# A change to a kernel

A Trainium2 kernel in raw Bass. Each change is traced through the code before it is run; then its result is given, and at the end why.

## The inputs

From the reference program:

~~~python
D_MODEL = 2048
BATCH = 1
SEQ = 256
DEPTH = 1
MEM_LEN = 256
MEM_HEADS = 4
MEM_HEAD_DIM = D_MODEL // MEM_HEADS
BLOCK_Q = 128
SB_HEADS = 8
SB_HEAD_DIM = D_MODEL // 16
SB_WIDTH = SB_HEADS * SB_HEAD_DIM
DIFF_HEADS = 8
DIFF_V_DIM = D_MODEL // 16
DIFF_QK_DIM = DIFF_V_DIM // 2
DIFF_Q_WIDTH = DIFF_HEADS * 2 * DIFF_QK_DIM
DIFF_WIDTH = DIFF_HEADS * DIFF_V_DIM
MIX_WIDTH = SB_WIDTH + DIFF_WIDTH
IN_SPLITS = (SB_WIDTH, SB_WIDTH, SB_WIDTH, DIFF_Q_WIDTH, DIFF_Q_WIDTH, DIFF_WIDTH)
IN_WIDTH = sum(IN_SPLITS)
ROPE_DIM = DIFF_QK_DIM // 4
ROPE_THETA = 500000.0
PEER_HEADS = 8
N_KEYS = 128
N_EXPERTS = N_KEYS * N_KEYS
PEER_TOPK = 16
PEER_QUERY_DIM = 256
PEER_HALF = PEER_QUERY_DIM // 2
PEER_TOKEN_BLOCK = 128
LN_EPS = 1e-5
RMS_EPS = 1e-6
DEEPNORM_ALPHA = (2 * DEPTH) ** 0.25
DEEPNORM_BETA = (8 * DEPTH) ** -0.25
kernel_name = "hybrid_stickbreak_diffattn_peer_deepnorm"
_drawn_inputs = setup_inputs
def setup_inputs(seed: int = 0) -> dict:
    key = jax.random.key(seed)
    ks = jax.random.split(key, 24)
    f32 = jnp.float32
    beta = DEEPNORM_BETA
    nrm = lambda k, shape: jax.random.normal(k, shape, dtype=f32)
    col_scale = jnp.concatenate([jnp.ones((2 * SB_WIDTH,), f32), beta * jnp.ones((SB_WIDTH,), f32),
                                 jnp.ones((2 * DIFF_Q_WIDTH,), f32), beta * jnp.ones((DIFF_WIDTH,), f32)])
    mkv_scale = jnp.concatenate([jnp.ones((D_MODEL,), f32), beta * jnp.ones((D_MODEL,), f32)])
    return {
        "x": nrm(ks[0], (BATCH, SEQ, D_MODEL)),
        "mem": nrm(ks[1], (BATCH, MEM_LEN, D_MODEL)),
        "w_in": nrm(ks[2], (DEPTH, D_MODEL, IN_WIDTH)) * (D_MODEL ** -0.5) * col_scale,
        "sb_norm_gain": 1.0 + 0.02 * nrm(ks[3], (DEPTH, SB_HEADS, SB_HEAD_DIM)),
        "df_lambda": 0.1 * nrm(ks[4], (DEPTH, 4, DIFF_QK_DIM)),
        "df_subln_gain": 1.0 + 0.02 * nrm(ks[5], (DEPTH, DIFF_V_DIM)),
        "w_o": nrm(ks[6], (DEPTH, MIX_WIDTH, D_MODEL)) * (MIX_WIDTH ** -0.5) * beta,
        "ln1_gain": 1.0 + 0.02 * nrm(ks[7], (DEPTH, D_MODEL)),
        "ln1_bias": 0.02 * nrm(ks[8], (DEPTH, D_MODEL)),
        "w_mq": nrm(ks[9], (DEPTH, D_MODEL, D_MODEL)) * (D_MODEL ** -0.5),
        "w_mkv": nrm(ks[10], (DEPTH, D_MODEL, 2 * D_MODEL)) * (D_MODEL ** -0.5) * mkv_scale,
        "w_mo": nrm(ks[11], (DEPTH, D_MODEL, D_MODEL)) * (D_MODEL ** -0.5) * beta,
        "ln2_gain": 1.0 + 0.02 * nrm(ks[12], (DEPTH, D_MODEL)),
        "ln2_bias": 0.02 * nrm(ks[13], (DEPTH, D_MODEL)),
        "w_pq": nrm(ks[14], (DEPTH, D_MODEL, PEER_HEADS * PEER_QUERY_DIM)) * (D_MODEL ** -0.5),
        "peer_sub_keys": nrm(ks[15], (DEPTH, 2, N_KEYS, PEER_HALF)) * (PEER_HALF ** -0.5),
        "peer_u": nrm(ks[16], (DEPTH, N_EXPERTS, D_MODEL)) * (D_MODEL ** -0.5),
        "peer_v": nrm(ks[17], (DEPTH, N_EXPERTS, D_MODEL)) * beta,
        "ln3_gain": 1.0 + 0.02 * nrm(ks[18], (DEPTH, D_MODEL)),
        "ln3_bias": 0.02 * nrm(ks[19], (DEPTH, D_MODEL)),
    }
def setup_inputs(seed=0):
    import zlib
    import numpy as np
    out = dict(_drawn_inputs(seed))
    spreads = {}
    factors = {'df_lambda': 3.234,
     'ln3_gain': 23.036,
     'ln3_bias': 23.541,
     'df_subln_gain': 2.676,
     'sb_norm_gain': 2.927}
    for name, (base, spread) in spreads.items():
        noise = np.random.default_rng([zlib.crc32(name.encode()), seed]).standard_normal(out[name].shape)
        drawn = base * np.exp(spread * noise) if base else spread * noise
        out[name] = __import__('jax').numpy.asarray(drawn.astype(out[name].dtype))
    for name, factor in factors.items():
        out[name] = (out[name] * factor).astype(out[name].dtype)
    return out
~~~

## The kernel

This version passes the check below. Parts that the changes do not touch are left out, as marked.

~~~python
import math
from contextlib import ExitStack
import concourse.bass as bass
from concourse import mybir
F32 = mybir.dt.float32
F32R = mybir.dt.float32r
U32 = mybir.dt.uint32
ALU = mybir.AluOpType
ACT = mybir.ActivationFunctionType
AX_X = mybir.AxisListType.X
P = 128
BANK = 512
NEG_BIG = -1.0e30
NEG_MAX = -3.0e38
ROPE_THETA = 500000.0
LAMBDA_INIT = 0.8 - 0.6 * math.exp(-0.3 * 0)
LN_EPS, RMS_EPS = 1e-5, 1e-6
ALPHA = 2.0 ** 0.25
class Steps:
    def __init__(self, eng, sem):
        self.eng, self.sem, self.base, self.n = eng, sem, 0, 0
    def did(self, ins):
        ins.then_inc(self.sem, 1)
        self.n += 1
    def wait(self, but=0):
        self.eng.wait_ge(self.sem, self.base + self.n - but)
    def enter(self, i, per):
        self.start, self.per = self.base + self.n, per
        self.base, self.n = self.start + i * per, 0
    def leave(self, times):
        assert self.n == self.per, (self.n, self.per)
        self.base, self.n = self.start + times * self.per, 0
def layer_program(nc, x, mem, w_in, sb_gain, df_lambda, df_gain, w_o, ln1_g, ln1_b, w_mq, w_mkv,
                  w_mo, ln2_g, ln2_b, w_pq, sub_keys, peer_u, peer_v, ln3_g, ln3_b, rope, out):
    D = x.shape[2]
    NT = x.shape[1] // P
    T = NT * P
    KB = D // P
    SK = 2
    NS = KB // SK
    NP = D // BANK
    SBH, DH = sb_gain.shape[1], sb_gain.shape[2]
    SBW = SBH * DH
    QD = df_lambda.shape[2]
    ROT = rope.shape[1] // 2
    PH = w_pq.shape[2] // (2 * P)
    NKEY = sub_keys.shape[2]
    TOPK = 16
    MH = 4
    MB = KB // MH
    SB_SCALE, DF_SCALE, M_SCALE = DH ** -0.5, QD ** -0.5, (D // MH) ** -0.5
    assert (P, T, KB, NP) == (DH, 2 * P, 16, 4) and NKEY == P and PH == SBH == 8
    x_rows = x[0].rearrange("(t p) n -> p t n", p=P)
    mem_rows = mem[0].rearrange("(t p) n -> p t n", p=P)
    out_rows = out[0].rearrange("(t p) n -> p t n", p=P)
    gates_dram = nc.dram_tensor("gates_scratch", (P * P * T,), F32, kind="Internal").ap()
    x2_dram = nc.dram_tensor("x2_scratch", (P, NT * D), F32, kind="Internal").ap()
    gates_by_one = gates_dram.rearrange("(e one) -> e one", one=1)
    gates_by_expert = gates_dram.rearrange("(e t) -> e t", t=T)
    with ExitStack() as ctx:
        def sb(name, cols, dt=F32):
            return ctx.enter_context(nc.sbuf_tensor(name, [P, cols], dt))
        def sem(name):
            return ctx.enter_context(nc.semaphore(name))
        RC = NT * D
        RAW, SPLIT = 8, 4
        SC = SK * BANK
        base = -(-nc.sbuf_base // 32) * 32
        TEMPS = 5632
        arena = sb("arena", 7 * RC + (RAW + 2 * SPLIT) * SC + TEMPS)
        def at(name, col, cols, dt=F32):
            return nc.alloc_sbuf_tensor_at(name, [P, cols], dt, offset=base + 4 * col)
        RING = (RAW + 2 * SPLIT) * SC
        HOME = {0: RING, 2: RING + RC, 4: RING + 2 * RC, 6: RING + 3 * RC, 1: RING + 4 * RC, 3: RING + 5 * RC,
                5: RING + 6 * RC}
        TA = RING + 7 * RC
        r0, r1, r2, r3, r4, r5, r6 = [at(f"region{n}", HOME[n], RC) for n in range(7)]
        p0, p1, p3, p4 = [at(f"parts{n}", HOME[n], RC, F32R) for n in (0, 1, 3, 4)]
        ring = at("weight_ring", 0, RING)
        ta = at("temps", TA, TEMPS)
        ta_parts = at("temp_parts", TA, TEMPS, F32R)
        split_ring = at("split_ring", RAW * SC, 2 * SPLIT * SC, F32R)
        def blocks(r):
            return r[:, :].rearrange("p (k t) -> p k t", k=KB)
        def rows(r):
            return r[:, :].rearrange("p (t n) -> p t n", t=NT)
        def parts(hi, lo):
            return [[r[:, k * T:(k + 1) * T] for k in range(KB)] for r in (hi, lo)]
        def mixed_rest(k):
            kind, b, hh = k // SBH, k % SBH // 2, k % 2
            c = kind * D + hh * SBW + b * T
            return p3[:, c:c + T]
        xT = memT = parts(p0, p4)
        mixedT = [parts(p1, p3)[0], [mixed_rest(k) for k in range(KB)]]
        x1T = coT = x2T = parts(p1, p3)
        mixed_lo = p3[:, :].rearrange("p (m h n) -> p m h n", m=2, h=2)
        cqT = blocks(r0)
        sb_v, df_v = rows(r2)[:, :, 0:SBW], rows(r2)[:, :, SBW:D]
        z1 = rows(r0)
        x1 = rows(r2)
        df_qk = rows(r3)
        gain_b, bias_b = r4[:, 0:D], r4[:, D:2 * D]
        x_in, mkT, x2 = rows(r5), blocks(r5), rows(r5)
        mem_in, mv, key_scores = rows(r6), rows(r6), rows(r6)
        def slots(r, n, first=0):
            return [r[:, (first + s) * SC:(first + s + 1) * SC] for s in range(n)]
        raw, w_hi, w_lo = slots(ring, RAW), slots(split_ring, SPLIT), slots(split_ring, SPLIT, SPLIT)
        UW = KB // 2 * P
        US = 3
        UNITS = 2 * NKEY
        NATIVE = 2 * 3 * NT * PH
        u_raw = [at(f"u_raw{s}", HOME[5] + s * UW, UW) for s in range(US)]
        u_t = [at(f"u_turned{s}", HOME[5] + (US + s) * UW, UW) for s in range(US)]
        u_lo = [at(f"u_lo{s}", HOME[5] + (US + s) * UW, UW, F32R) for s in range(US)]
        u_hi = [at(f"u_hi{s}", HOME[5] + (2 * US + s) * UW, UW, F32R) for s in range(US)]
        xw = r0
        E = at("experts", 0, NKEY * T)
        HALF, QTR = D // 2, D // 4
        v_raw = [r5[:, s * HALF:(s + 1) * HALF] for s in range(4)]
        v_hi, v_lo = [[p3[:, (4 * n + s) * QTR:(4 * n + s + 1) * QTR] for s in range(4)] for n in range(2)]
        e_hi, e_lo = [[ta_parts[:, 4096 + (2 * n + s) * T:4096 + (2 * n + s + 1) * T] for s in range(2)]
                      for n in range(2)]
        g_ring = [ta[:, 5120 + s * T:5120 + (s + 1) * T] for s in range(2)]
        gain3_b, bias3_b = ta[:, 0:D], ta[:, D:2 * D]
        x2_back = rows(r1)
        def by_mixed(a):
            return a.rearrange("p (h k q s) -> p h k q s", h=2, q=4, s=32)
        def mixed_parts(q):
            return [(slice((2 * q + n) * T, (2 * q + n + 1) * T), 2 * (q % 2) + n) for n in range(2)]
        y_out = rows(r0)
        ident = sb("ident", P)
        before = sb("before", P)
        neg_after = sb("neg_after", P)
        neg_ones = sb("neg_ones", P)
        causal = sb("causal", T)
        rope_cs = sb("rope_cs", NT * 2 * ROT)
        sbg = sb("sbg", SBW)
        dfg = sb("dfg", DH)
        keysT = sb("keysT", 2 * NKEY)
        iota = sb("iota", TOPK)
        small = sb("small", 128)
# ... lines 142 to 146 left out
        HR = ROT // 2
        k_st = ta[:, 0:512]
        df_st = ta[:, 512:1536].rearrange("p (t q c) -> p t q c", t=NT, q=2)
        ZC = 3 * P
# ... lines 151 to 184 left out
        ps = ctx.enter_context(nc.psum_tensor("ps", [P, 8, BANK], F32))
        def bank(b, n=1):
            return ps[:, b:b + n, :].rearrange("p b c -> p (b c)")
# ... lines 188 to 200 left out
        s_ready, stick_ready = sem("s_ready"), sem("stick_ready")
        smax_ready, p_ready, wexp_in, wexp_out = sem("smax_ready"), sem("p_ready"), sem("wexp_in"), sem("wexp_out")
        w_ready, pw_ready = sem("w_ready"), sem("pw_ready")
        o_ready, pT_ready, pT_copied = sem("o_ready"), sem("pT_ready"), sem("pT_copied")
        ss_ready, ms_ready, rms_ready, o_normed = sem("ss_ready"), sem("ms_ready"), sem("rms_ready"), sem("o_normed")
        do_ready, oT_ready, oT_hi, oT_copied = sem("do_ready"), sem("oT_ready"), sem("oT_hi"), sem("oT_copied")
        z_landed, gb_landed = sem("z_landed"), sem("gb_landed")
        var_ready, rstd_ready, x_ready = sem("var_ready"), sem("rstd_ready"), sem("x_ready")
        cs_ready, cmax_ready, cp_ready, cn_ready = sem("cs_ready"), sem("cmax_ready"), sem("cp_ready"), sem("cn_ready")
        cT_ready, cT_copied = sem("cT_ready"), sem("cT_copied")
        co_ready, co_hi, co_copied = sem("co_ready"), sem("co_hi"), sem("co_copied")
        keys_landed, keysT_ready, keysT_copied = sem("keys_landed"), sem("keysT_ready"), sem("keysT_copied")
        ks_ready, ks_copied = sem("ks_ready"), sem("ks_copied")
        spilled, x2_landed = sem("spilled"), sem("x2_landed")
        zeros_set, zeroed, g_added = sem("zeros_set"), sem("zeroed"), sem("g_added")
        top_ready, gexp_ready, gate_ready = sem("top_ready"), sem("gexp_ready"), sem("gate_ready")
        u_landed = [sem(f"u_landed{s}") for s in range(US)]
        u_turned, u_hi_ready, u_lo_ready, u_used = sem("u_turned"), sem("u_hi_ready"), sem("u_lo_ready"), sem("u_used")
        gelu_ready = sem("gelu_ready")
        g_landed, e_scaled = [sem(f"g_landed{s}") for s in range(2)], sem("e_scaled")
        v_landed = [sem(f"v_landed{s}") for s in range(4)]
        e_hi_ready, e_lo_ready, v_hi_ready, v_lo_ready = sem("e_hi_ready"), sem("e_lo_ready"), sem("v_hi_ready"), sem("v_lo_ready")
        v_used = sem("v_used")
        waited = sem("waited")
        y_ready, y_stored = sem("y_ready"), sem("y_stored")
        PS = 2 * NS
        IN_PAIRS = w_in.shape[2] // (2 * BANK)
        MKV0 = IN_PAIRS
        WO0 = MKV0 + w_mkv.shape[2] // (2 * BANK)
        MQ0 = WO0 + NP // 2
        MO0 = MQ0 + NP // 2
        PQ0 = MO0 + NP // 2
        BODIES = SBH // 2
        CREDIT = 2
        HELD = 3
        QUERY_LOADS = PQ0 * (PS // RAW)
        block = ctx.enter_context(nc.Block())
        @block.sync
        def _(sp):
            def load_x(qs):
                for q in qs:
                    cols = slice(q * BANK, (q + 1) * BANK)
                    sp.dma_start(x_in[:, :, cols], x_rows[:, :, cols]).then_inc(x_landed[q], 16)
            def load_pair(w, i, pair, first=False):
                for j in range(PS):
                    if not (first and j < RAW):
                        sp.wait_ge(lo_ready, pair * PS + (j + 1 - RAW))
                    cols = w[0][:, bass.ds(i * 2 * BANK + (j // NS) * BANK, BANK)]
                    src = cols.rearrange("(s k p) n -> s p k n", s=NS, p=P)[j % NS]
                    dst = raw[j % RAW].rearrange("p (k n) -> p k n", k=SK)
                    sp.dma_start(dst, src).then_inc(w_landed[j % RAW], 16)
                    if first and j == 1:
                        load_x(range(2, NP))
            load_x(range(2))
# ... lines 255 to 261 left out
            def load_query_weights(pair, js):
                rows_of = w_pq[0].rearrange("(m q k s) n -> m q s k n", m=2, q=4, k=KB // 2)
                for j in js:
                    sp.wait_ge(lo_ready, (PQ0 + pair) * PS + (j + 1 - RAW))
                    m, k = j % NS // 4, SK * (j % 4)
                    cols = slice((2 * pair + j // NS) * BANK, (2 * pair + j // NS + 1) * BANK)
                    for q in range(4):
                        dst = raw[j % RAW][32 * q:32 * q + 32, :].rearrange("p (k n) -> p k n", k=SK)
                        sp.dma_start(dst, rows_of[m][q][:, k:k + SK, cols]).then_inc(w_landed[j % RAW], 16)
# ... lines 271 to 274 left out
            load_query_weights(1, range(PS))
            def load_u(i, h, slot):
                src = peer_u[0][bass.ds(i * P, P), h * (D // 2):(h + 1) * (D // 2)]
                src = src.rearrange("(c r) (q x) -> q r c x", c=4, q=4)
                for q in range(4):
                    dst = u_raw[slot][32 * q:32 * q + 32, :].rearrange("p (c x) -> p c x", c=4)
                    sp.dma_start(dst, src[q]).then_inc(u_landed[slot], 16)
            sp.wait_ge(spilled, 16)
            sp.wait_ge(turned, 32)
            for u in range(US):
                load_u(u // 2, u % 2, u)
            for u in range(US, 8):
                sp.wait_ge(u_turned, u - US + 1)
                load_u(u // 2, u % 2, u % US)
            with sp.Fori(0, (UNITS - 8) // 6 - 0) as n:
                for k in range(6):
                    u = 8 + k
                    sp.wait_ge(u_turned, n * 6 + (u - US + 1))
                    load_u(n * 3 + u // 2, u % 2, u % US)
            for u in range(8 + (UNITS - 8) // 6 * 6, UNITS):
                sp.wait_ge(u_turned, u - US + 1)
                load_u(u // 2, u % 2, u % US)
            def load_gates(i, b):
                sp.dma_start(g_ring[b], gates_by_expert[bass.ds(i * P, P), :]).then_inc(g_landed[b], 16)
            def load_v(i, b, first=False):
                for n in range(2):
                    if first:
                        sp.wait_ge(u_turned, UNITS)
                        if 2 * b + n == 3:
                            sp.wait_ge(u_used, UNITS)
                    else:
                        sp.wait_ge(v_lo_ready, i * 4 + (2 * n + 2 - 8))
                    sp.dma_start(v_raw[2 * b + n], peer_v[0][bass.ds(i * NKEY, NKEY), n * HALF:(n + 1) * HALF])\
                        .then_inc(v_landed[2 * b + n], 16)
# ... lines 309 to 311 left out
            for b in range(2):
                load_v(b, b, first=True)
            sp.wait_ge(u_used, UNITS)
            for t in range(NT):
                for c in range(8):
# ... lines 317 to 330 left out
        def _(pe):
            def turn(src, group, nth):
                if nth >= 4:
                    pe.wait_ge(turned_taken, nth - 3)
                for k in (2 * group, 2 * group + 1):
                    for t in range(NT):
                        c = (k % 2) * T + t * P
                        m = nc.tensor.transpose(ps[:, 4 + nth % 4, c:c + P], src[:, t, k * P:(k + 1) * P], ident[:, :])
                m.then_inc(turned, 1)
# ... lines 340 to 365 left out
            def panel(kind, s, pair, acts):
                slices(kind, range(s * NS, (s + 1) * NS), pair, acts, s, 1)
            def section(kind, first_pair, pairs, acts):
                with pe.Fori(first_pair, first_pair + pairs) as pair:
                    for s in range(2):
                        panel(kind, s, pair, acts)
            def rest_of_pair(pair, acts):
                slices("cols", range(4, NS), pair, acts, 0, 1)
                panel("cols", 1, pair, acts)
# ... lines 375 to 391 left out
            def attention_body(b, kind):
# ... lines 393 to 395 left out
                for hh in range(2):
# ... lines 397 to 399 left out
                    nc.tensor.matmul(ps[:, 2 + hh, T:ZC], k_st[:, hh * T + P:(hh + 1) * T], r1[:, bass.ds(q0 + P, P)],
                                     start=True, stop=True).then_inc(z_ready, 1)
                pe.wait_ge(df_staged, b + 1)
                pe.wait_ge(pT_copied, b * 2 + CREDIT)
# ... lines 404 to 421 left out
                for hh in range(2):
# ... lines 423 to 425 left out
                    nc.tensor.matmul(ps[:, 2 + hh, P:T], neg_ones[:, :], sp_z[hh][:, T:ZC], start=False, stop=True,
                                     skip_group_check=True).then_inc(stick_ready, 1)
                slices(kind, range(4, 8), pair, memT, 0, 0)
                for hh in range(2):
# ... lines 430 to 470 left out
            def turn_norm(src, nth, first_chunk, pair, acts, chunks):
                for g in range(8):
                    if g % chunks == 0:
                        pe.wait_ge(x_ready, first_chunk + g // 2 + chunks // 2)
                    turn(src, g, nth + g)
                    if g in (3, 7):
                        pe.wait_ge(turned_lo_ready, nth - 16 + g // 2 + 1)
                        slices("cols", range(g // 2 - 1, g // 2 + 1), pair, acts, 0, 1)
                pe.wait_ge(turned_taken, nth + 8)
                pe.wait_ge(turned_lo_ready, nth - 8)
# ... lines 481 to 497 left out
            for g in range(KB // 2):
# ... lines 499 to 507 left out
                m.then_inc(co_ready, 1)
            pe.wait_ge(co_copied, KB // 2)
            section("rows", MO0, NP // 2, coT)
            pe.wait_ge(keys_landed, 16)
# ... lines 512 to 514 left out
            pe.wait_ge(keysT_copied, 1)
            turn_norm(x2, 24, 4, PQ0, x2T, 4)
            def key_products(pair, s):
                pe.wait_ge(proj_taken, pair * 2 + s + 1 + CREDIT)
                pe.wait_ge(ks_copied, pair * 2 + s - 2 * PQ0 + CREDIT - 1)
                for t in range(NT):
                    for n in range(4):
                        m = nc.tensor.matmul(ps[:, 4 + 2 * s + t, n * P:(n + 1) * P], pq_st[s][:, n, t * P:(t + 1) * P],
                                             keysT[:, (n % 2) * NKEY:(n % 2 + 1) * NKEY], start=True, stop=True)
                m.then_inc(ks_ready, 1)
            for pair in range(PQ0, PQ0 + NP // 2):
                slices("cols", range(4 if pair == PQ0 else 0, NS), pair, x2T, 0, 1)
                slices("cols", range(8, 10), pair, x2T, 1, 1)
                key_products(pair, 0)
                slices("cols", range(10, 16), pair, x2T, 1, 1)
                key_products(pair, 1)
            def native_unit(i, h, slot, b):
                pe.wait_ge(u_turned, i * 2 + (h + 1))
                for k in range(KB // 2):
                    kk = h * (KB // 2) + k
                    m = nc.tensor.matmul(ps[:, b, 0:T], u_t[slot][:, k * P:(k + 1) * P], xw[:, kk * T:(kk + 1) * T],
                                         start=kk == 0, stop=kk == KB - 1)
                m.then_inc(u_used, 1)
            def split_unit(i, h, slot, b):
                pe.wait_ge(u_lo_ready, i * 2 + (h + 1 - NATIVE))
                for k in range(KB // 2):
                    kk = h * (KB // 2) + k
                    c = slice(k * P, (k + 1) * P)
                    for n, (u, x) in enumerate(((u_hi[slot], x2T[0]), (u_hi[slot], x2T[1]), (u_lo[slot], x2T[0]))):
                        m = nc.tensor.matmul(ps[:, b, 0:T], u[:, c], x[kk], start=kk == 0 and n == 0,
                                             stop=kk == KB - 1 and n == 2)
                m.then_inc(u_used, 1)
            def expert_block(unit_kind, i, b):
                pe.wait_ge(gelu_ready, i + 1)
                for h in range(2):
                    unit_kind(i, h, (2 * b + h) % US, b)
            with pe.Fori(0, NATIVE // 6) as n:
                for b in range(3):
                    expert_block(native_unit, n * 3 + b, b)
            with pe.Fori(0, (UNITS - NATIVE) // 6) as n:
                for b in range(3):
                    expert_block(split_unit, n * 3 + (NATIVE // 2 + b), b)
            for i in range(NKEY - NKEY % 3, NKEY):
                expert_block(split_unit, i, i % 3)
            def products(t, q, b, first=False):
                c = slice(t * P, (t + 1) * P)
                for n, (e, v) in enumerate(((e_hi[b], v_hi[q]), (e_hi[b], v_lo[q]), (e_lo[b], v_hi[q]))):
                    m = nc.tensor.matmul(ps[:, 4 * t + q, :], e[:, c], v, start=first and n == 0, stop=False,
                                         skip_group_check=True)
                return m
            def last_block(i, b):
                pe.wait_ge(e_lo_ready, i + 1)
                for t in range(NT):
                    for q in range(4):
                        if t == 0:
                            pe.wait_ge(v_lo_ready, i * 4 + (q + 1))
                        m = products(t, q, b)
                    m.then_inc(v_used, 2)
            def mix_block(i, b, first=False):
                for q in range(4):
                    if q == 0:
                        pe.wait_ge(e_lo_ready, i + 1)
                    pe.wait_ge(v_lo_ready, i * 4 + (q + 1))
                    for t in range(NT):
                        m = products(t, q, b, first)
                    m.then_inc(v_used, 1)
            pe.wait_ge(gelu_ready, NKEY + HELD)
            for b in range(2):
                mix_block(b, b, first=b == 0)
# ... lines 584 to 589 left out
        def _(act):
# ... lines 591 to 601 left out
            def copy_turned(dst, nth, groups):
                for g in groups:
                    act.wait_ge(turned, nth + g + 1)
                    nc.scalar.activation(dst[:, g * 2 * T:(g + 1) * 2 * T], ps[:, 4 + (nth + g) % 4, :],
                                         ACT.Copy).then_inc(turned_hi, 1)
            def copy_turned_whole(dst, nth, whole_of):
                for g in range(8):
                    act.wait_ge(turned, nth + g + 1)
                    nc.scalar.activation(dst[:, g * 2 * T:(g + 1) * 2 * T], ps[:, 4 + g % 4, :], ACT.Copy)\
                        .then_inc(turned_hi, 1)
                    if whole_of is whole and g >= 4:
                        act.wait_ge(turned_lo_ready, g - 3)
                    nc.scalar.activation(whole_of[g % len(whole_of)], ps[:, 4 + g % 4, :], ACT.Copy)\
                        .then_inc(turned_taken, 1)
            def split_hi(pair, js, start=False):
                for j in js:
                    nth = pair * (PS // RAW) + j // RAW + 1
                    if isinstance(pair, int) and nth > QUERY_LOADS:
                        act.wait_ge(w_landed[j % RAW], QUERY_LOADS * 16 + (nth - QUERY_LOADS) * 64)
                    else:
                        act.wait_ge(w_landed[j % RAW], nth * 16)
                    if not start:
                        act.wait_ge(w_used, pair * PS + (j + 1 - SPLIT))
                    nc.scalar.activation(w_hi[j % SPLIT], raw[j % RAW], ACT.Copy).then_inc(hi_ready, 1)
            def take(kind, dst, col, pair, s, b0):
                act.wait_ge(w_used, pair * PS + (s + 1) * NS)
                if kind == "rows":
                    nc.scalar.activation(dst[:, :, bass.ds(col, BANK)], ps[:, b0:b0 + 2, :],
                                         ACT.Copy).then_inc(proj_taken, 1)
                else:
                    nc.scalar.activation(dst[:, bass.ds(col, 2 * BANK)], bank(b0, 2), ACT.Copy).then_inc(proj_taken, 1)
            def split_pair(pair, take_panel=lambda s: None):
                for s in range(2):
                    split_hi(pair, range(4 + 8 * s, 11 + 8 * s))
                    take_panel(s)
                    split_hi(pair, [11 + 8 * s])
            def section(kind, dst, first_pair, pairs, width=BANK):
                with act.Fori(0, pairs) as i:
                    split_pair(i + first_pair,
                               lambda s: take(kind, dst, (i * 2 + s) * width, i + first_pair, s, 2 * s))
# ... lines 642 to 651 left out
            def attention_body(b, kind):
                for hh in range(2):
                    act.wait_ge(dfT_ready, b * 2 + hh + 1)
                    nc.scalar.activation(dfT[hh], ps[:, 4 + hh, :], ACT.Copy).then_inc(dfT_copied, 1)
                pair = b + MKV0
                for hh in range(2):
# ... lines 658 to 687 left out
                for hh in range(2):
                    act.wait_ge(pT_ready, b * 2 + hh + 1)
                    nc.scalar.activation(pT[hh], ps[:, 4 + hh, 0:ZC], ACT.Copy).then_inc(pT_copied, 1)
                split_hi(pair, range(12, 16))
                act.wait_ge(do_ready, b + 1)
# ... lines 693 to 696 left out
                act.wait_ge(oT_ready, b * 2 + 1)
                nc.scalar.activation(p1[:, bass.ds(b * 2 * T, 2 * T)], ps[:, 2, :], ACT.Copy).then_inc(oT_hi, 1)
                split_hi(pair, range(16, 19))
                take(kind, dst, i * 2 * width + width, pair, 1, 0)
                split_hi(pair, [19])
                act.wait_ge(oT_ready, b * 2 + 2)
                nc.scalar.activation(p1[:, bass.ds(b * 2 * T + SBH * T, 2 * T)], ps[:, 7, :],
                                     ACT.Copy).then_inc(oT_hi, 1)
            act.preload_act_table_set("natural_log_exp_and_others")
            for first, kind in ((0, "cols"), (BODIES // 2, "rows")):
# ... lines 707 to 721 left out
            for h in range(MH):
                act.wait_ge(cT_ready, h + 1)
                nc.scalar.activation(c_pT[:, h, :, :], ps[:, h, :].rearrange("p (m q) -> p m q", m=NT),
                                     ACT.Copy).then_inc(cT_copied, 1)
            for g in range(KB // 2):
                act.wait_ge(co_ready, g + 1)
# ... lines 728 to 731 left out
            act.wait_ge(keysT_ready, 1)
            nc.scalar.activation(keysT[:, :], ps[:, 7, 0:2 * NKEY], ACT.Copy).then_inc(keysT_copied, 1)
            copy_turned_whole(p1, 24, [xw[:, g * 2 * T:(g + 1) * 2 * T] for g in range(8)])
            def gates(n):
                act.wait_ge(top_ready, n + 1)
                nc.scalar.activation(top, top, ACT.Exp, bias=ntop, accum_out=gsum).then_inc(gexp_ready, 1)
            for i in range(NP // 2):
                def take_scores(s):
                    act.wait_ge(ks_ready, i * 2 + s + 1)
                    nc.scalar.activation(key_scores[:, :, bass.ds((i * 2 + s) * BANK, BANK)],
                                         ps[:, 4 + 2 * s:6 + 2 * s, :], ACT.Copy).then_inc(ks_copied, 1)
                def take_queries(s):
                    act.wait_ge(w_used, (PQ0 + i) * PS + (s + 1) * NS)
                    if s == 0:
                        act.wait_ge(ks_copied, i * 2 + CREDIT)
                    nc.scalar.activation(pq_st[s].rearrange("p b t -> p (b t)"), bank(2 * s, 2),
                                         ACT.Copy).then_inc(proj_taken, 1)
                if i == 0:
                    split_hi(PQ0, range(4, 11))
                    take_queries(0)
                    split_hi(PQ0, [11])
                    take_scores(0)
                    split_hi(PQ0, range(12, 16))
                    split_hi(PQ0, range(16, 19))
                    take_queries(1)
                    split_hi(PQ0, [19])
                    take_scores(1)
                    split_hi(PQ0, range(20, 24))
                else:
                    split_hi(PQ0 + i, range(8, 11))
                    take_queries(0)
                    split_hi(PQ0 + i, [11])
                    take_scores(0)
                    split_hi(PQ0 + i, range(12, 16))
                    take_queries(1)
                    take_scores(1)
            def take_hidden(i, b):
                act.wait_ge(u_used, i * 2 + 2)
                nc.scalar.activation(E[:, bass.ds(i * T, T)], ps[:, b, 0:T], ACT.Gelu).then_inc(gelu_ready, 1)
            def unit_hi(u, slot):
                act.wait_ge(u_turned, u + 1)
                nc.scalar.activation(u_hi[slot][:, :], u_t[slot][:, :], ACT.Copy).then_inc(u_hi_ready, 1)
            act.preload_act_table_set("gelu_and_others")
            with act.Fori(0, NT * PH - 1) as n:
                for b in range(3):
                    take_hidden(n * 3 + b, b)
                    if b == 1:
                        gates(n)
            i = NATIVE // 2 - 3
            take_hidden(i, 0)
            unit_hi(NATIVE, 0)
            take_hidden(i + 1, 1)
            gates(NT * PH - 1)
            unit_hi(NATIVE + 1, 1)
            unit_hi(NATIVE + 2, 2)
            take_hidden(i + 2, 2)
            act.preload_act_table_set("gelu_and_others")
            with act.Fori(0, (UNITS - NATIVE) // 6) as n:
                for b in range(3):
                    for h in range(2):
                        unit_hi(n * 6 + (NATIVE + 3 + 2 * b + h), (2 * b + h) % US)
                    take_hidden(n * 3 + (NATIVE // 2 + b), b)
            unit_hi(UNITS - 1, (UNITS - 1) % US)
            for i in range(NKEY - NKEY % 3, NKEY):
                take_hidden(i, i % 3)
            def expert_parts(i, b, first=False):
                act.wait_ge(e_scaled, i + 1)
                if not first:
                    act.wait_ge(v_used, i * 4 - 4)
                nc.scalar.activation(e_hi[b], E[:, bass.ds(i * T, T)], ACT.Copy).then_inc(e_hi_ready, 1)
            def v_parts(pair, b, first=False, last=False):
                i = pair * 2 + b
                for q in range(4):
                    if q % 2 == 0:
                        act.wait_ge(v_landed[2 * b + q // 2], pair * 16 + 16)
                    if not first:
                        act.wait_ge(v_used, i * 4 + (q - 3))
                    nc.scalar.activation(v_hi[q], v_raw[2 * b + q // 2][:, q % 2 * QTR:(q % 2 + 1) * QTR],
                                         ACT.Copy).then_inc(v_hi_ready, 1)
                    if q == 1 and not last:
                        expert_parts(i + 1, 1 - b, first)
            act.wait_ge(u_used, UNITS)
            expert_parts(0, 0, True)
            v_parts(0, 0, first=True)
            v_parts(0, 1)
            with act.Fori(1, NKEY // 2 - 1) as pair:
                for b in range(2):
                    v_parts(pair, b)
            v_parts(NKEY // 2 - 1, 0)
            v_parts(NKEY // 2 - 1, 1, last=True)
        @block.gpsimd
        def _(pool):
# ... lines 824 to 843 left out
            ZW = 2048
# ... lines 845 to 851 left out
            def power(src, dst, nth):
                pool.wait_ge(ms_ready, nth)
                nc.gpsimd.tensor_tensor(dst, src, nhalf, ALU.pow).then_inc(rms_ready, 1)
            def attention_body(b):
                pool.wait_ge(z_ready, b * 2 + 2)
                pool.wait_ge(dfT_ready, b * 2 + 2)
                stage(b + 1)
                powers(b)
            def stage(b):
                nc.gpsimd.tensor_copy(k_st, r1[:, bass.ds(b * 2 * T + SBH * T, 2 * T)]).then_inc(k_staged, 1)
                src = df_qk.rearrange("p t (q c) -> p t q c", q=2)[:, :, :, bass.ds(b * 2 * P, 2 * P)]
                for t in range(NT):
                    m = nc.gpsimd.tensor_copy(df_st[:, t], src[:, t])
                m.then_inc(df_staged, 1)
            def powers(b):
                power(ss, rs, b * 2 + 1)
                power(dss, drs, b * 2 + 2)
# ... lines 869 to 899 left out
            def carry_wait():
                pool.sem_inc(waited, 1)
            for n in range(NT * PH):
                pool.wait_ge(gate_ready, n + 1)
# ... lines 904 to 906 left out
                for j in range(n * TOPK, (n + 1) * TOPK):
                    pool.indirect_dma_start(gates_by_one, bass.IndirectOffsetOnAxis(ap=idx_all[:, j:j + 1], axis=0),
                                            gate_all[:, j:j + 1], None, compute_op=ALU.add).then_inc(g_added, 16)
            pool.wait_ge(u_used, UNITS)
            pool.dma_start(gain3_b, ln3_g[0].partition_broadcast(P)).then_inc(gb_landed, 16)
            pool.dma_start(bias3_b, ln3_b[0].partition_broadcast(P)).then_inc(gb_landed, 16)
# ... lines 913 to 916 left out
        def _(dve):
            steps = Steps(dve, dve_step)
            def chain(ins):
                steps.did(ins)
                steps.wait()
            def turned_lo(dst, nth, groups):
                for g in groups:
                    hi, lo = [r[:, g * 2 * T:(g + 1) * 2 * T] for r in dst]
                    dve.wait_ge(turned_hi, nth + g + 1)
                    nc.vector.tensor_tensor(lo, ps[:, 4 + (nth + g) % 4, :], hi.bitcast(F32),
                                            ALU.subtract).then_inc(turned_taken, 1)
            def split_lo(pair, js):
                for j in js:
                    dve.wait_ge(hi_ready, pair * PS + j + 1)
                    nc.vector.tensor_tensor(w_lo[j % SPLIT], raw[j % RAW], w_hi[j % SPLIT].bitcast(F32),
                                            ALU.subtract).then_inc(lo_ready, 1)
# ... lines 933 to 969 left out
            def rms_norm(b, nth, src_bank, sums, root, gain_of, dst):
                dve.wait_ge(ss_ready, nth)
                nc.vector.tensor_scalar(sums, sums, 1.0 / DH, RMS_EPS, ALU.mult, ALU.add).then_inc(ms_ready, 1)
                dve.wait_ge(rms_ready, nth)
                for c in range(4):
                    m = nc.vector.scalar_tensor_tensor(out=dst[:, c, :], in0=ps[:, src_bank, c * P:(c + 1) * P],
                                                       scalar=root[:, c:c + 1], in1=gain_of(c // 2),
                                                       op0=ALU.mult, op1=ALU.mult)
                m.then_inc(o_normed, 1)
            def attention_body(b):
# ... lines 980 to 1001 left out
                for hh in range(2):
                    dve.wait_ge(stick_ready, b * 2 + hh + 1)
                    nc.vector.tensor_tensor(e_z[hh], e_z[hh], ps[:, 2 + hh, 0:ZC], ALU.add).then_inc(wexp_in, 1)
                for hh in range(2):
                    dve.wait_ge(wexp_out, b * 2 + hh + 1)
# ... lines 1007 to 1030 left out
            def mixed_rests(b, kind, src_bank):
                dve.wait_ge(oT_hi, b * 2 + kind + 1)
                nc.vector.tensor_tensor(mixed_lo[:, kind, :, bass.ds(b * T, T)],
                                        ps[:, src_bank, :].rearrange("p (h t) -> p h t", h=2),
                                        p1[:, bass.ds(b * 2 * T + kind * SBH * T, 2 * T)].bitcast(F32)
                                        .rearrange("p (h t) -> p h t", h=2), ALU.subtract).then_inc(oT_copied, 1)
# ... lines 1037 to 1040 left out
            def residual(z, x_old, first_pair):
                with dve.Fori(0, NP // 2) as i:
                    steps.enter(i, 2)
                    for s in range(2):
# ... lines 1045 to 1048 left out
                        nc.vector.scalar_tensor_tensor(out=z[:, :, cols], in0=x_old[:, :, cols], scalar=ALPHA,
                                                       in1=ps[:, 2 * s:2 * s + 2, :], op0=ALU.mult,
                                                       op1=ALU.add).then_inc(proj_taken, 1)
                        split_lo(i + first_pair, [11 + 8 * s])
                        dve.wait_ge(proj_taken, i * 2 + (2 * first_pair + s + 1 + CREDIT))
# ... lines 1054 to 1057 left out
            def norm(z, dst, nth):
# ... lines 1059 to 1061 left out
                steps.wait()
                nc.vector.tensor_scalar(veps, mvar[:, :, 1], LN_EPS, None, ALU.add).then_inc(var_ready, 1)
                dve.wait_ge(gb_landed, (32, 32 + 16 + 128)[nth])
                for q in range(NP):
# ... lines 1066 to 1096 left out
            for h in range(MH):
# ... lines 1098 to 1102 left out
                m.then_inc(cn_ready, 1)
            for g in range(KB // 2):
                hi, lo = [r[:, g * 2 * T:(g + 1) * 2 * T] for r in (p1, p3)]
                dve.wait_ge(co_hi, g + 1)
                nc.vector.tensor_tensor(lo, ps[:, 4 + g % 4, :], hi.bitcast(F32), ALU.subtract).then_inc(co_copied, 1)
            residual(x1, x1, MO0)
            norm(x1, x2, 1)
            split_lo(PQ0, range(4, 2 * PS))
            def turn_unit(u, slot, nth, held=True):
                dve.wait_ge(u_landed[slot], nth * 64)
                if held:
                    dve.wait_ge(u_used, u - (US - 1))
                nc.vector.transpose(u_t[slot][:, :].rearrange("p (k c r) -> p c k r", k=KB // 2, c=4),
                                    u_raw[slot][:, :].rearrange("p (c k s) -> p c k s", c=4, k=KB // 2)).then_inc(u_turned, 1)
            def unit_lo(u, slot):
                dve.wait_ge(u_hi_ready, u - (NATIVE - 1))
                nc.vector.tensor_tensor(u_lo[slot][:, :], u_t[slot][:, :], u_hi[slot][:, :].bitcast(F32),
                                        ALU.subtract).then_inc(u_lo_ready, 1)
            def retrieve(n, turn):
                both = [slice(s * NKEY, (s + 1) * NKEY) for s in range(2)]
                first = [slice(16 * s, 16 * s + 8) for s in range(2)]
                second = [slice(16 * s + 8, 16 * s + 16) for s in range(2)]
                nc.vector.tensor_copy(sc, r6[:, bass.ds(n * 2 * NKEY, 2 * NKEY)])
                dve.drain()
                for s in range(2):
                    nc.vector.max(val[:, first[s]], sc[:, both[s]])
                dve.drain()
                for s in range(2):
                    nc.vector.match_replace(sc_left[:, both[s]], val[:, first[s]], sc[:, both[s]], NEG_MAX)
                for s in range(2):
                    nc.vector.max_index(ix[:, first[s]], val[:, first[s]], sc[:, both[s]])
                turn(0)
                dve.drain()
                for s in range(2):
                    nc.vector.max(val[:, second[s]], sc_left[:, both[s]])
                dve.drain()
                for s in range(2):
                    nc.vector.max_index(ix[:, second[s]], val[:, second[s]], sc_left[:, both[s]])
                grid = lambda a: a.rearrange("p (i j) -> p i j", j=TOPK)
                nc.vector.tensor_tensor(grid(cand), val[:, 0:16].unsqueeze(2).to_broadcast([P, TOPK, TOPK]),
                                        val[:, 16:32].unsqueeze(1).to_broadcast([P, TOPK, TOPK]), ALU.add)
                turn(1)
                dve.drain()
# ... lines 1146 to 1171 left out
                dve.drain()
                nc.vector.tensor_reduce(picked, grid(hot_v), AX_X, ALU.add)
                dve.drain()
                nc.vector.scalar_tensor_tensor(out=idxf, in0=picked[:, 0:16], scalar=float(NKEY),
                                               in1=picked[:, 16:32], op0=ALU.mult, op1=ALU.add)
                turn(5)
                dve.wait_ge(gexp_ready, n + 1)
                nc.vector.reciprocal(gsum, gsum)
                dve.drain()
                nc.vector.tensor_scalar(idx_all[:, bass.ds(n * TOPK, TOPK)], idxf, float(T), token[:, bass.ds(n, 1)],
                                        ALU.mult, ALU.add)
                nc.vector.tensor_scalar(gate_all[:, bass.ds(n * TOPK, TOPK)], top, gsum, None, ALU.mult)\
                    .then_inc(gate_ready, 1)
            for u in range(US):
                turn_unit(u, u, 1, held=False)
            dve.wait_ge(ks_copied, NP + CREDIT)
            with dve.Fori(0, NT * PH - 1) as n:
                retrieve(n, lambda k: turn_unit(n * 6 + (US + k), k % US, n * 2 + (2 + k // US)))
            def turn_last(k):
                n = NT * PH - 1
                turn_unit(n * 6 + (US + k), k % US, n * 2 + (2 + k // US))
                if k >= 4:
                    unit_lo(NATIVE + k - 4, k - 4)
            retrieve(NT * PH - 1, turn_last)
            with dve.Fori(0, (UNITS - NATIVE) // 6) as n:
                for k in range(6):
                    u = NATIVE + US + k
                    turn_unit(n * 6 + u, u % US, n * 2 + (u // US + 1))
                    unit_lo(n * 6 + (u - 1), (u - 1) % US)
            u = UNITS - 1
            turn_unit(u, u % US, u // US + 1)
            unit_lo(u - 1, (u - 1) % US)
            unit_lo(u, u % US)
            def scale(i, b):
                dve.wait_ge(g_landed[b], i // 2 * 16 + 16 if isinstance(i, int) else i * 8 + (16 - 8 * b))
                now = E[:, bass.ds(i * T, T)]
                nc.vector.tensor_tensor(now, now, g_ring[b], ALU.mult).then_inc(e_scaled, 1)
            def rests(i, b, last=False):
                dve.wait_ge(e_hi_ready, i + 1)
                nc.vector.tensor_tensor(e_lo[b], E[:, bass.ds(i * T, T)], e_hi[b].bitcast(F32), ALU.subtract)\
                    .then_inc(e_lo_ready, 1)
                if not last:
                    scale(i + 1, 1 - b)
                for q in range(4):
                    dve.wait_ge(v_hi_ready, i * 4 + (q + 1))
                    nc.vector.tensor_tensor(v_lo[q], v_raw[2 * b + q // 2][:, q % 2 * QTR:(q % 2 + 1) * QTR],
                                            v_hi[q].bitcast(F32), ALU.subtract).then_inc(v_lo_ready, 1)
            dve.wait_ge(gelu_ready, NKEY + HELD)
            scale(0, 0)
            with dve.Fori(0, NKEY // 2 - 1) as i:
                for b in range(2):
                    rests(i * 2 + b, b)
            rests(NKEY - 2, 0)
            rests(NKEY - 1, 1, last=True)
            for t in range(NT):
                dve.wait_ge(v_used, NKEY * 4 - 2 + 2 * t)
                if t == 0:
                    dve.wait_ge(x2_landed, 256)
# ... lines 1230 to 1238 left out
                chain(nc.vector.bn_aggr(mvar[:, t, :], stats[:, t].rearrange("p q c -> p (q c)")))
                nc.vector.tensor_scalar(veps[:, t:t + 1], mvar[:, t, 1:2], LN_EPS, None, ALU.add).then_inc(var_ready, 1)
                dve.wait_ge(gb_landed, 208)
                halves_of = [slice(n * D // 2, (n + 1) * D // 2) for n in range(2)]
# ... lines 1243 to 1246 left out
                for n, c in enumerate(halves_of):
                    steps.wait(but=1 - n)
                    nc.vector.scalar_tensor_tensor(out=y_out[:, t, c], in0=y_out[:, t, c], scalar=rstd[:, t:t + 1],
                                                   in1=bias3_b[:, c], op0=ALU.mult, op1=ALU.add).then_inc(y_ready, 1)
_INS = ["x", "mem", "w_in", "sb_norm_gain", "df_lambda", "df_subln_gain", "w_o", "ln1_gain", "ln1_bias",
        "w_mq", "w_mkv", "w_mo", "ln2_gain", "ln2_bias", "w_pq", "peer_sub_keys", "peer_u", "peer_v",
        "ln3_gain", "ln3_bias"]
def rope_table(tokens, rot):
    import numpy as np
    half = rot // 2
    freq = np.power(np.float32(ROPE_THETA), -np.arange(half, dtype=np.float32) * np.float32(2.0) / np.float32(rot))
    ang = np.arange(tokens, dtype=np.float32)[:, None] * freq.astype(np.float32)[None, :]
    cos, sin = np.cos(ang), np.sin(ang)
    return np.concatenate([cos, cos, -sin, sin], axis=1).astype(np.float32)
def kernel(**inputs):
# ... lines 1262 to 1268 left out
    args = [nc.dram_tensor(n, a.shape, mybir.dt.from_np(a.dtype), kind="ExternalInput").ap()
            for n, a in arrays.items()]
    out = nc.dram_tensor("out_dram", (1, tokens, width), F32, kind="ExternalOutput").ap()
# ... lines 1272 to 1274 left out
~~~

## The check

Each version is built for the chip and then run in the instruction-level simulator with its race detector on. The run must end, and the outputs must be finite and agree with the reference within bounds. A version can fail by a data race, a semaphore race, a deadlock, NaN or inf, wrong values, a read of memory that it has not written, or a refusal by the build. The simulator fills memory that was never written with NaN and refuses most reads of bytes that still belong to an earlier tile.

## Change 1, to the kernel above

~~~diff
--- before.py
+++ after.py
@@ -75,7 +75,9 @@
                 5: RING + 6 * RC}
         TA = RING + 7 * RC
         r0, r1, r2, r3, r4, r5, r6 = [at(f"region{n}", HOME[n], RC) for n in range(7)]
-        p0, p1, p3, p4 = [at(f"parts{n}", HOME[n], RC, F32R) for n in (0, 1, 3, 4)]
+        p0, p4 = [at(f"parts{n}", HOME[n], RC, F32R) for n in (0, 4)]
+        x_parts = at("x_parts", HOME[1], 2 * RC, F32R)
+        p1, p3 = x_parts[:, 0:RC], x_parts[:, RC:2 * RC]
         ring = at("weight_ring", 0, RING)
         ta = at("temps", TA, TEMPS)
         ta_parts = at("temp_parts", TA, TEMPS, F32R)
@@ -114,6 +116,7 @@
         u_lo = [at(f"u_lo{s}", HOME[5] + (US + s) * UW, UW, F32R) for s in range(US)]
         u_hi = [at(f"u_hi{s}", HOME[5] + (2 * US + s) * UW, UW, F32R) for s in range(US)]
         xw = r0
+        x_both = x_parts[:, :].rearrange("p (n k t) -> p k n t", n=2, k=KB)
         E = at("experts", 0, NKEY * T)
         HALF, QTR = D // 2, D // 4
         v_raw = [r5[:, s * HALF:(s + 1) * HALF] for s in range(4)]
@@ -216,12 +219,12 @@
         top_ready, gexp_ready, gate_ready = sem("top_ready"), sem("gexp_ready"), sem("gate_ready")
         u_landed = [sem(f"u_landed{s}") for s in range(US)]
         u_turned, u_hi_ready, u_lo_ready, u_used = sem("u_turned"), sem("u_hi_ready"), sem("u_lo_ready"), sem("u_used")
-        gelu_ready = sem("gelu_ready")
+        gelu_ready, s_taken, s_summed = sem("gelu_ready"), sem("s_taken"), sem("s_summed")
         g_landed, e_scaled = [sem(f"g_landed{s}") for s in range(2)], sem("e_scaled")
         v_landed = [sem(f"v_landed{s}") for s in range(4)]
         e_hi_ready, e_lo_ready, v_hi_ready, v_lo_ready = sem("e_hi_ready"), sem("e_lo_ready"), sem("v_hi_ready"), sem("v_lo_ready")
         v_used = sem("v_used")
-        waited = sem("waited")
+        waited, waited_act = sem("waited"), sem("waited_act")
         y_ready, y_stored = sem("y_ready"), sem("y_stored")
         PS = 2 * NS
         IN_PAIRS = w_in.shape[2] // (2 * BANK)
@@ -540,9 +543,10 @@
                 for k in range(KB // 2):
                     kk = h * (KB // 2) + k
                     c = slice(k * P, (k + 1) * P)
-                    for n, (u, x) in enumerate(((u_hi[slot], x2T[0]), (u_hi[slot], x2T[1]), (u_lo[slot], x2T[0]))):
-                        m = nc.tensor.matmul(ps[:, b, 0:T], u[:, c], x[kk], start=kk == 0 and n == 0,
-                                             stop=kk == KB - 1 and n == 2)
+                    nc.tensor.matmul(ps[:, b, :].rearrange("p (n t) -> p n t", n=2), u_hi[slot][:, c], x_both[:, kk],
+                                     start=kk == 0, stop=False, skip_group_check=True)
+                    m = nc.tensor.matmul(ps[:, b, 0:T], u_lo[slot][:, c], x2T[0][kk], start=False, stop=kk == KB - 1,
+                                         skip_group_check=True)
                 m.then_inc(u_used, 1)
             def expert_block(unit_kind, i, b):
                 pe.wait_ge(gelu_ready, i + 1)
@@ -768,6 +772,14 @@
             def take_hidden(i, b):
                 act.wait_ge(u_used, i * 2 + 2)
                 nc.scalar.activation(E[:, bass.ds(i * T, T)], ps[:, b, 0:T], ACT.Gelu).then_inc(gelu_ready, 1)
+            def take_first(i, b):
+                act.wait_ge(u_used, i * 2 + 2)
+                nc.scalar.activation(E[:, bass.ds(i * T, T)], ps[:, b, 0:T], ACT.Copy).then_inc(s_taken, 1)
+            def take_summed(i):
+                act.wait_ge(s_summed, i - (NATIVE // 2 - 1))
+                act.sem_inc(waited_act, 1)
+                now = E[:, bass.ds(i * T, T)]
+                nc.scalar.activation(now, now, ACT.Gelu).then_inc(gelu_ready, 1)
             def unit_hi(u, slot):
                 act.wait_ge(u_turned, u + 1)
                 nc.scalar.activation(u_hi[slot][:, :], u_t[slot][:, :], ACT.Copy).then_inc(u_hi_ready, 1)
@@ -788,12 +800,14 @@
             act.preload_act_table_set("gelu_and_others")
             with act.Fori(0, (UNITS - NATIVE) // 6) as n:
                 for b in range(3):
-                    for h in range(2):
-                        unit_hi(n * 6 + (NATIVE + 3 + 2 * b + h), (2 * b + h) % US)
-                    take_hidden(n * 3 + (NATIVE // 2 + b), b)
+                    unit_hi(n * 6 + (NATIVE + 3 + 2 * b), (2 * b) % US)
+                    take_first(n * 3 + (NATIVE // 2 + b), b)
+                    unit_hi(n * 6 + (NATIVE + 4 + 2 * b), (2 * b + 1) % US)
+                    take_summed(n * 3 + (NATIVE // 2 + b))
             unit_hi(UNITS - 1, (UNITS - 1) % US)
             for i in range(NKEY - NKEY % 3, NKEY):
-                take_hidden(i, i % 3)
+                take_first(i, i % 3)
+                take_summed(i)
             def expert_parts(i, b, first=False):
                 act.wait_ge(e_scaled, i + 1)
                 if not first:
@@ -1118,6 +1132,10 @@
                 dve.wait_ge(u_hi_ready, u - (NATIVE - 1))
                 nc.vector.tensor_tensor(u_lo[slot][:, :], u_t[slot][:, :], u_hi[slot][:, :].bitcast(F32),
                                         ALU.subtract).then_inc(u_lo_ready, 1)
+            def add_halves(i, b):
+                dve.wait_ge(s_taken, i - (NATIVE // 2 - 1))
+                now = E[:, bass.ds(i * T, T)]
+                nc.vector.tensor_tensor(now, now, ps[:, b, T:2 * T], ALU.add).then_inc(s_summed, 1)
             def retrieve(n, turn):
                 both = [slice(s * NKEY, (s + 1) * NKEY) for s in range(2)]
                 first = [slice(16 * s, 16 * s + 8) for s in range(2)]
@@ -1197,11 +1215,15 @@
                 for k in range(6):
                     u = NATIVE + US + k
                     turn_unit(n * 6 + u, u % US, n * 2 + (u // US + 1))
+                    if k % 2 == 1:
+                        add_halves(n * 3 + (NATIVE // 2 + k // 2), k // 2)
                     unit_lo(n * 6 + (u - 1), (u - 1) % US)
             u = UNITS - 1
             turn_unit(u, u % US, u // US + 1)
             unit_lo(u - 1, (u - 1) % US)
             unit_lo(u, u % US)
+            for i in range(NKEY - NKEY % 3, NKEY):
+                add_halves(i, i % 3)
             def scale(i, b):
                 dve.wait_ge(g_landed[b], i // 2 * 16 + 16 if isinstance(i, int) else i * 8 + (16 - 8 * b))
                 now = E[:, bass.ds(i * T, T)]
~~~

### Trace

1. The diff, in order:
 - `p1, p3` become slices of a new F32R tensor `x_parts` of 2*RC columns at HOME[1]; `p0, p4` stay as they were.
 - `x_both` is a view of `x_parts`, [P, 16, 2, 256].
 - New semaphores: `s_taken`, `s_summed`, `waited_act`.
 - `split_unit`: three matmuls per kk become two. The first writes all 512 columns of bank b, the second columns 0:T.
 - ACT gets `take_first` (Copy of ps 0:T into E) and `take_summed` (Gelu in place on E). The split loop and the tail use them.
 - DVE gets `add_halves` (E += ps[:, b, T:2T]), placed in the split loop at odd k and in the tail.

2. Addresses. SC = 1024 and RING = 16*1024 = 16384. RC = 4096. HOME[1] = 16384 + 4*4096 = 32768, HOME[3] = 36864, HOME[5] = 40960. `x_parts` covers 32768 to 40960, exactly the old `parts1` and `parts3`. No space is added: the tensor is placed at an offset inside the arena. The printed users (`r[:, k * T:(k + 1) * T]`, `p1[:, bass.ds(...)]`, `p3[:, :].rearrange`, `.bitcast(F32)`) all start by slicing, which a view allows as well as a handle does. Some users are left out, so those are not judged.

3. Does `x_both[:, kk]` pick the right data? `"p (n k t) -> p k n t"` with n=2, k=16 gives t=256. Item kk is [P, 2, 256] at columns kk*256 and 4096 + kk*256, that is `x2T[0][kk]` and `x2T[1][kk]`. The partition is dim 0 alone. The high half is written through p1 by `copy_turned_whole(p1, ...)`. The low half is p3, the very bytes the removed matmul read as `x2T[1]`. Both are now under the name `x_parts`. The dtype is F32R, as for `u_hi`. Closed.

4. Matmul legality. The moving operand is 2*256 = 512 columns and the output is 512 fp32 = 2 KiB, one bank. The Trainium skill's PSUM page sets one bank as the limit for a matmul output, so it is met exactly.

5. Accumulation. At kk=0, h=0, `start=kk == 0` clears the bank's bits and writes all 512 columns, setting them. The next matmul, `u_lo` by `x2T[0][0]`, has start=False and adds in 0:T. kk=1..15 add to both halves. There is only one start per block, so no second clear drops the upper half, the hazard the same page describes. At the end 0:T holds hi*hi + lo*hi and T:2T holds hi*lo. The upper half never gets stop=True. `skip_group_check=True` is set, and `products` likewise has stop=False throughout on banks that are read afterwards; the page says `last_mm` has no effect. The sum of halves is the old three-term product, apart from rounding order.

6. Native units still write only 0:T and use `take_hidden`. NATIVE = 96, so blocks 0..47. The split loop has (256-96)//6 = 26 trips, blocks 48..125, then 126 and 127. 48%3 = 0, so PE bank b, ACT b and DVE k//2 agree. Tail `i % 3` gives 0 and 1, agreeing with PE.

7. Bank reuse. PE block i waits `gelu_ready >= i + 1`. With HELD = 3 (the final wait is `NKEY + HELD`; the initial increments are in left-out lines), that means blocks 0..i-3 have had Gelu. Block 51 reuses bank 0 and needs Gelu of 48. ACT issues that after `s_summed >= 1`, which the DVE add of 48 raises on completion. So PE's write follows both ACT's read of 0:T and DVE's read of T:2T. Can ACT and DVE collide in the bank? `add_halves` waits `s_taken >= i - 47`, raised when ACT's copy of that block completes, so they do not overlap. PE is then in another bank.

8. Counts: block 48 gives s_taken 1 and wait 48-47 = 1. Block 87 gives 40 and 40. Block 127 gives 80 and 80. `s_summed` has the same numbers. Each has one incrementing engine. `waited_act` is only incremented, 80 times, and nobody waits on it.

9. Deadlock, first trip. Before it, units 0..98 are turned and 96, 97 have lows.
 - DVE k=0: turn 99 needs u_used 97; unit 96 has its low. `unit_lo(98)` needs u_hi_ready 3, given by ACT's `unit_hi(NATIVE + 2, 2)`.
 - k=1: turn 100 needs u_used 98; unit 97 has its low. Then `add_halves(48, 0)` needs s_taken 1.
 - ACT: `unit_hi(99)` needs u_turned 100, done. `take_first(48)` needs u_used 98, done. DVE adds, then `unit_lo(99)` finds u_hi_ready 4.
 - ACT `unit_hi(100)` needs u_turned 101, issued before the add. Then `take_summed(48)`.
 - k=2: turn 101 needs u_used 99, unit 98, whose block 49 needs gelu_ready 50, block 46 done. `unit_lo(100)` needs highs 5, given before `take_summed(48)`.
 - k=3: turn 102; unit 99 has its low. ACT `unit_hi(101)`, then `take_first(49)` at u_used 100. No cycle.
 - k=5: turn 104; add 50 follows ACT `unit_hi(103)` (turned at k=4) and u_used 102; low 101 was made at k=3.

10. Middle trip n=13: DVE k=1 turns 178, adds block 87, needing s_taken 40. ACT needs `unit_hi(177)`, turned at k=0, and u_used 176, units through 175. Turn 178 already waited for u_used 176. The pattern repeats. Slots: unit_hi(177) uses slot 0 and 177%3 = 0; 178 uses slot 1.

11. Last trip and tail. n=25 turns to 254, adds 125, lows to 253. DVE then turns 255 at u_used 253: block 126 needs gelu_ready 127, Gelu through 123, and low 252 is done. ACT finishes `take_summed(125)`, then `unit_hi(255)` at u_turned 256. DVE makes lows 254 and 255; PE uses 254 and 255 after Gelu through 124. ACT `take_first(126)` meets DVE's `add_halves(126, 0)`, then 127 in alternation. gelu_ready ends at 131, which `NKEY + HELD` needs. No hang.

12. Slot data: could `unit_hi` now overwrite a high still used? It waits u_turned u+1, and that turn waited u_used u-2, so unit u-3 is finished. `u_lo` overlays `u_t`; `unit_lo` still follows `unit_hi` through u_hi_ready, which also gives the DVE its read-after-write wait on the turn.

13. E: 32768 columns, 0..32767, so it ends where `x_parts` begins and never touches `x_both`. Block 64 on covers `xw`, read by native units that were finished earlier. Blocks 112 on cover r6, read by `retrieve` before the DVE turns that ACT waited for. The in-place sequence is ACT copy, DVE add after s_taken, ACT Gelu after s_summed. `scale(0, 0)` waits for all Gelus.

14. Operands: the add has one SBUF and one PSUM input, SBUF output, fp32, all starting at partition 0, so the two-PSUM-input warning does not apply. ACT Copy is in every table set by the ScalarE page, so the gelu set stays valid. `sem_inc` on ACT sits between a wait and the Gelu; ACT executes its stream behind that wait, as Pool's `carry_wait` does. Three more semaphores are added; the printed ones are far below 256.

15. Weighing: the riskiest new access is DVE's read of `ps[:, b, T:2T]`, beside ACT's read and PE's next write in the same bank. It is closed by `dve.wait_ge(s_taken, ...)` on one side and `act.wait_ge(s_summed, ...)` before the `gelu_ready` increment on the other. What remains is left-out uses of p1 and p3 and unseen builder checks. The forecast is a pass.

Verdict before the run: it passes the check (chance of passing: 88 in 100).

### Result

The version passed the check. It also gave the right result on a Trainium2 chip.

## Why change 1 passed

A near version read memory that it had not written, or went out of bounds:

~~~text
RuntimeError: Attempt to read data for sbuf tensor x_both_parts_76 (id: 34) accessed memory that's potentially conflicting with
  - parts1_57 (line 72, 
~~~

From that version to this one:

~~~diff
--- before.py
+++ after.py
@@ -76,5 +76,7 @@
         TA = RING + 7 * RC
         r0, r1, r2, r3, r4, r5, r6 = [at(f"region{n}", HOME[n], RC) for n in range(7)]
-        p0, p1, p3, p4 = [at(f"parts{n}", HOME[n], RC, F32R) for n in (0, 1, 3, 4)]
+        p0, p4 = [at(f"parts{n}", HOME[n], RC, F32R) for n in (0, 4)]
+        x_parts = at("x_parts", HOME[1], 2 * RC, F32R)
+        p1, p3 = x_parts[:, 0:RC], x_parts[:, RC:2 * RC]
         ring = at("weight_ring", 0, RING)
         ta = at("temps", TA, TEMPS)
@@ -115,5 +117,5 @@
         u_hi = [at(f"u_hi{s}", HOME[5] + (2 * US + s) * UW, UW, F32R) for s in range(US)]
         xw = r0
-        x_both = at("x_both_parts", HOME[1], 2 * RC, F32R)[:, :].rearrange("p (n k t) -> p k n t", n=2, k=KB)
+        x_both = x_parts[:, :].rearrange("p (n k t) -> p k n t", n=2, k=KB)
         E = at("experts", 0, NKEY * T)
         HALF, QTR = D // 2, D // 4
~~~

The change could most easily break in how `x_both` names its bytes. One matmul in `split_unit` now reads the high and low halves together through `x_both[:, kk]`. `copy_turned_whole(p1, ...)` writes the high half through `p1`. The printed line that keeps this right is `p1, p3 = x_parts[:, 0:RC], x_parts[:, RC:2 * RC]`, with `x_both` taken as a view of the same `x_parts`. Writer and reader then use one tensor, at columns 32768 to 40959.

The near version placed a separate tensor, `at("x_both_parts", HOME[1], 2 * RC, F32R)`, over the same addresses, while `p1` was still `parts1`. The message names the pair: a read of `x_both_parts` conflicts with `parts1`. The rule comes from the message and the check above: most reads are refused when their bytes still belong to an overlapping tensor of another name. The address and layout were the same in both versions, so only the name differs. The near version on a chip: not run.

The new PSUM read is ordered too. `add_halves` waits for `s_taken`, and `take_summed` waits for `s_summed` before it raises `gelu_ready`. The matmul's output is 2 * 256 = 512 fp32 columns, one bank, and `start=kk == 0` clears its bits only once per block.

The trace in hindsight. The forecast was right. Step 3 decided it by noting that both halves are "now under the name `x_parts`", which is the point the near version fails on; step 15 ranked the PSUM read as riskier, and that read is closed by the waits in step 7. The recounts agree: 26 trips, blocks 48 to 125, `s_taken` 1, 40 and 80, and `gelu_ready` ending at 131. Step 7 rested on left-out increments for the three initial counts of `gelu_ready`, and step 2 left open the unseen users of `p1` and `p3`. The simulator pass settles for this build that those users and the builder accept the views; the separate chip run also gave the right result.

To carry over. When a change reads two placed tensors as one wider operand, check that the bytes are written through the same tensor that the new view is taken from, since an equal address under a second name was refused here.
